# A change to a kernel

A Trainium2 kernel in Tile. Each change is traced through the code before it is run; then its result is given, and at the end why.

## The inputs

From the reference program:

~~~python
D_MODEL = 1024
BATCH = 1
SEQ = 512
DEPTH = 1
HEAD_DIM = D_MODEL // 16
RET_HEADS = 8
NSA_HEADS = 8
NSA_KV_GROUPS = 2
HEADS_PER_GROUP = NSA_HEADS // NSA_KV_GROUPS
RET_WIDTH = RET_HEADS * HEAD_DIM
NSA_WIDTH = NSA_HEADS * HEAD_DIM
MIX_WIDTH = RET_WIDTH + NSA_WIDTH
KV_WIDTH = NSA_KV_GROUPS * HEAD_DIM
RET_CHUNK = 128
RET_ROPE_BASE = 10000.0
NSA_ROPE_BASE = 500000.0
ROPE_DIM = HEAD_DIM // 4
CMP_BLOCK = 32
CMP_STRIDE = 16
CMP_HIDDEN = 256
SLC_BLOCK = 64
SLC_TOPK = 16
WINDOW = 512
NSA_QBLK = 64
NEG = -1e30
BIG = 1e9
EPS = 1e-6
SPLITS = (RET_WIDTH, RET_WIDTH, RET_WIDTH, RET_WIDTH, NSA_WIDTH, 6 * KV_WIDTH, 3 * NSA_HEADS, NSA_WIDTH)
PROJ_WIDTH = sum(SPLITS)
MLA_HEADS = 8
QK_NOPE = 64
QK_ROPE = 32
QK_HEAD = QK_NOPE + QK_ROPE
V_HEAD = 64
Q_LORA = 256
KV_LORA = 128
ROPE_THETA = 10000.0
Q_BLOCK = 128
RWKV_HEADS = 8
RWKV_HEAD = 64
RWKV_DIM = RWKV_HEADS * RWKV_HEAD
DECAY_LORA = 64
AAA_LORA = 64
GATE_LORA = 128
GN_EPS = 64e-5
PEER_HEADS = 8
TOPK = 16
def setup_inputs(seed=0):
    out = dict(first_inputs(seed))
    for name, value in second_inputs(seed + 1).items():
        if name != "x":
            out[name + "_2"] = value
    return out
def setup_inputs(seed=0):
    import zlib
    import numpy as np
    out = dict(_drawn_inputs(seed))
    spreads = {}
    factors = {'g_post': 3.475,
     'cmp_pe_k': 8.0,
     'cmp_w1_k': 3.345,
     'cmp_w2_k': 3.394,
     'cmp_pe_v': 8.0,
     'norm_mix_2': 5.172,
     'q_a_norm_2': 64.0,
     'w_uq_2': 19.383,
     'kv_a_norm_2': 64.0,
     'q_norm_2': 64.0,
     'k_norm_2': 64.0,
     'w_decay_up_2': 64.0,
     'w_aaa_up_2': 3.54,
     'aaa_base_2': 5.076,
     'k_k_2': 64.0,
     'k_a_2': 7.406,
     'r_k_2': 4.053,
     'ln_x_w_2': 64.0,
     'ln_x_b_2': 200.0,
     'norm_ffn_2': 37.6,
     'w_ukv_2': 4.844,
     'w_o_mla_2': 4.837,
     'decay_base_2': 8.0,
     'w_query_2': 8.0,
     'sub_keys1_2': 8.0,
     'sub_keys2_2': 8.0,
     'expert_down_2': 8.0,
     'expert_up_2': 8.0}
    for name, (base, spread) in spreads.items():
        noise = np.random.default_rng([zlib.crc32(name.encode()), seed]).standard_normal(out[name].shape)
        drawn = base * np.exp(spread * noise) if base else spread * noise
        out[name] = __import__('jax').numpy.asarray(drawn.astype(out[name].dtype))
    for name, factor in factors.items():
        out[name] = (out[name] * factor).astype(out[name].dtype)
    return out
~~~

## The kernel

This version passes the check below. Parts that the changes do not touch are left out, as marked.

~~~python
import math
from contextlib import ExitStack, contextmanager
import numpy as np
import concourse.bass as bass
import concourse.bacc as bacc
import concourse.tile as tile
from concourse import mybir
from concourse.bass_utils import run_bass_kernel_spmd
# ... lines 9 to 14 stand in the diff
OP = mybir.AluOpType
AX = mybir.AxisListType
PSUM = bass.MemoryType.PSUM
T = 512
D = 1024
NC8 = 8
TWO_PI = 2.0 * math.pi
def rope_rows(dh, rot, base, tile_rows=128):
    half = rot // 2
    inv = np.power(float(base), -np.arange(half) / half).astype(np.float32)
    col = np.zeros(tile_rows, np.float32)
# ... lines 26 to 34 left out
def shape_constants():
    c = {}
    c["ident"] = np.eye(128, dtype=np.float32)
    c["ones"] = np.ones((128, 128), np.float32)
    bd = np.zeros((128, 128), np.float32)
    bd[:64, :64] = 1.0
    bd[64:, 64:] = 1.0
    c["bd1"] = bd
    c["bd64"] = bd / 64.0
    inv_r, c["perm_r"] = rope_rows(64, 64, 10000.0)
    inv_n, c["perm_n"] = rope_rows(64, 16, 500000.0)
    inv_m, c["perm_m"] = rope_rows(32, 32, 10000.0)
    t = np.arange(512)
    cols = np.zeros((128, 8), np.float32)
    cols[:, 0], cols[:, 1], cols[:, 2] = inv_r, inv_n, inv_m
    cols[:, 3] = (np.arange(128) >= 31)
# ... lines 51 to 57 stand in the diff
        tt = b * 128 + np.arange(128)
        bias[b] = np.where(((16 * n + 31)[None, :] <= tt[:, None]) & (n < 31)[None, :], 0.0, -1e30)
# ... lines 60 to 66 stand in the diff
        off[k] = (o, o + c[k].shape[1])
        o += c[k].shape[1]
    h = np.arange(8)
    lg = np.log1p(-np.power(2.0, -5.0 - h))
    j = np.arange(128)
    i = np.arange(512)
# ... lines 73 to 79 stand in the diff
    m = [(s_ < t_) & same, (s_ <= t_) & same, (t_ % 2 == 1) & (s_ == t_ - 1)]
    for h in (2, 4, 8, 16, 32):
        m.append((s_ // (2 * h) == t_ // (2 * h)) & (s_ % (2 * h) >= h) & (t_ % (2 * h) < h))
    return np.stack(m, axis=1).astype(np.float32)
# ... lines 84 to 97 left out
    kc = w.shape[0] // 128
# ... lines 99 to 107 left out
def w_in_tiles():
    r = {}
    order = []
    def add(name, parts):
        r[name] = len(order)
        order.append(parts)
# ... lines 114 to 121 left out
    for nm, i in (("kc", 0), ("vc", 1), ("ks", 2), ("vs", 3), ("kw", 4), ("vw", 5)):
        add(nm, [(2560 + i * 128, 128)])
    for i in range(4):
        add(f"nq{i}", [(2048 + i * 64, 64), (2048 + (i + 4) * 64, 64)])
    add("ngl", [(3328, 24), (None, 104)])
# ... lines 127 to 138 stand in the diff
        self.tc, self.nc, self.a, self.off = tc, tc.nc, aps, off
        self.dbg = dbg
        self.ctx = ExitStack()
    def dump(self, name, ap):
        if self.dbg is not None and name in self.dbg:
            self.nc.sync.dma_start(self.dbg[name], ap)
    def pool(self, stack, name, bufs=1, space=None, side=None):
        kw = {}
        if space is not None:
            kw["space"] = space
        if side is not None:
            kw["side"] = side
        return stack.enter_context(self.tc.tile_pool(name=name, bufs=bufs, reuse_waits="tile", **kw))
    def banks(self, stack, **banks):
        self.bank, self.psp = banks, self.pool(stack, "psum", 1, PSUM)
    def ps(self, shape, name, tag="sm"):
        tag += self.s
        for t in (tag, "sm" + self.s, "pj"):
            if t in self.bank:
                break
        tag = t
        return self.psp.tile(shape, F32, name=name, tag=tag, bufs=self.bank[tag])
# ... lines 161 to 163 left out
        self.s, self.wp, self.rk = s, pool, rk
        with self.tc.high_priority(offset=n + 4000):
            yield
        self.s, self.wp, self.rk = old
    def split(self, hi, lo, src, eng=None):
        self.nc.scalar.activation(hi, src, AF.Copy)
        (eng or self.nc.vector).tensor_tensor(lo, src, hi, op=OP.subtract)
    def mm3(self, ps, parts):
        n = len(parts)
        for i, (wh, wl, xh, xl) in enumerate(parts):
            self.nc.tensor.matmul(ps, wh, xh, start=(i == 0), stop=False)
            self.nc.tensor.matmul(ps, wh, xl, start=False, stop=False)
            self.nc.tensor.matmul(ps, wl, xh, start=False, stop=(i == n - 1))
    def mm(self, ps, l, r, start=True, stop=True):
        self.nc.tensor.matmul(ps, l, r, start=start, stop=stop)
    def cst(self, name):
# ... lines 180 to 187 stand in the diff
    def sincos(self, pos, inv, sin_out, cos_out, wk):
        nc = self.nc
        ang = wk.tile([128, T], F32, name="ang")
        nc.vector.tensor_scalar(ang, pos, inv, None, op0=OP.mult)
        C1 = 6.28125
        rest = TWO_PI - C1
        C2 = float((np.array([rest], np.float32).view(np.uint32) & np.uint32(0xFFFFF000)).view(np.float32)[0])
        C3 = rest - C2
        M = 12582912.0
        for out, shift, add in ((sin_out, 0.0, 0.0), (cos_out, 0.25, math.pi / 2)):
            k = wk.tile([128, T], F32, name="k")
            nc.vector.tensor_scalar(k, ang, 1.0 / TWO_PI, shift, op0=OP.mult, op1=OP.add)
            nc.vector.tensor_scalar(k, k, M, None, op0=OP.add)
            nc.vector.tensor_scalar(k, k, M, None, op0=OP.subtract)
            r = wk.tile([128, T], F32, name="r")
            nc.vector.scalar_tensor_tensor(r, k, -C1, ang, op0=OP.mult, op1=OP.add)
            nc.vector.scalar_tensor_tensor(r, k, -C2, r, op0=OP.mult, op1=OP.add)
            nc.vector.scalar_tensor_tensor(r, k, -C3, r, op0=OP.mult, op1=OP.add)
            if add:
                nc.vector.tensor_scalar(r, r, add, None, op0=OP.add)
            nc.vector.tensor_scalar(r, r, math.pi, -math.pi, op0=OP.min, op1=OP.max)
            nc.scalar.activation(out, r, AF.Sin)
    def silu_cols(self, src, dst, wk):
        nc = self.nc
        th = wk.tile([128, 8], F32, name="sc_th", bufs=2)
        nc.scalar.activation(th, src, AF.Tanh, scale=0.5)
# ... lines 214 to 238 stand in the diff
            acc = ap.tile([128, 512], F32, name="ada_acc", bufs=1)
            for k in range(NC8):
                wt = ap.tile([128, 512], F32, name="ada_w", bufs=3)
# ... lines 242 to 263 left out
    def rms_T(self, sq_chunks, wk, r_out, fine=False):
# ... lines 265 to 267 left out
        ps = self.ps([128, n], "rms_ps")
# ... lines 269 to 271 left out
        nc.scalar.activation(ln, ps, AF.Ln, bias=self.col(4), scale=1.0 / D)
        nc.scalar.activation(r_out, ln, AF.Exp, scale=-0.5)
        if fine:
# ... lines 275 to 282 stand in the diff
            nc.scalar.activation(s, xt[c], AF.Square)
# ... lines 284 to 290 stand in the diff
            nc.vector.scalar_tensor_tensor(lo[:, c, :], t, shift[:, c:c + 1], hi[:, c, :], op0=OP.add, op1=OP.subtract)
    def ring(self, name):
        k, bufs = self.rk
        dt = F32 if name == "w_raw" else F32R
        return self.wp.tile([128, k, 128], dt, name=name + self.s, bufs=bufs[name == "w_raw"])
    def weights(self, bufs):
        self.wx = ExitStack()
# ... lines 298 to 308 stand in the diff
            ts = slice(i * n, i * n + n)
            self.mm3(o, [(wh[:, c, :m], wl[:, c, :m], hi[:, c, ts], lo[:, c, ts]) for c in range(kc)])
    def rope_T(self, q, perm, C, S, dests, wk):
        nc = self.nc
        ps = self.ps([128, T], "rope_ps")
        self.mm(ps, perm, q)
        t2 = wk.tile([128, T], F32, name="rope_t2", bufs=2)
        nc.vector.tensor_tensor(t2, ps, S, op=OP.mult)
        nc.vector.tensor_tensor(q, q, C, op=OP.mult)
        for out, rows in dests:
            nc.vector.tensor_tensor(out, q[rows, :], t2[rows, :], op=OP.add)
    def to_tokens(self, src, rows, dst):
        nc = self.nc
        ps = self.ps([128, 4, 128], "tt_ps", "tp")
# ... lines 323 to 334 stand in the diff
            e = wk.tile([128, T], F32, name="att_e", bufs=3)
            z = wk.tile([128, 1], F32, name="att_z", bufs=4)
            nc.scalar.activation(e[:, :n], ps[:, :n], AF.Exp, bias=nm, accum_out=z)
            rz = wk.tile([128, 1], F32, name="att_rz", bufs=4)
            nc.vector.reciprocal(rz, z)
            if gate is None:
                nc.vector.tensor_scalar(e[:, :n], e[:, :n], rz, None, op0=OP.mult)
            else:
                nc.vector.tensor_scalar(e[:, :n], e[:, :n], rz, gate(i), op0=OP.mult, op1=OP.mult)
            pt = self.ps([128, 4, 128], "att_pt", "tp")
            for j in range(i + 1):
                nc.tensor.transpose(pt[:, j, :], e[:, j * 128:(j + 1) * 128], self.cst("ident"))
            nc.scalar.activation(PT[:, 0:i + 1, i, :], pt[:, 0:i + 1, :], AF.Copy)
    def setup(self):
        nc, a = self.nc, self.a
        p = self.res = self.pool(self.ctx, "res")
        self.vec = p.tile([128, a["vecs"].shape[1]], F32, name="vecs")
# ... lines 352 to 358 stand in the diff
        nc.vector.tensor_copy(self.maskb, self.cst("negmask"))
        self.mod1 = p.tile([128, 24], F32, name="mod1")
        self.mod2 = p.tile([128, 48], F32, name="mod2")
        self.silu1 = p.tile([128, 8], F32, name="silu1")
        self.silu2 = p.tile([128, 8], F32, name="silu2")
        with self.tc.high_priority(offset=9000):
            self.silu_cols(self.v("c"), self.silu1, p)
        self.silu_cols(self.v("c2"), self.silu2, p)
        self.gs = [p.tile([128, 8], F32, name=f"gs{i}") for i in range(3)]
        self.gg = p.tile([128, 8], F32, name="gg1")
        self.s = ""
    def first(self):
        nc, a = self.nc, self.a
        I = self.cst("ident")
        order, idx = w_in_tiles()
        mod = self.mod1
        lo_, hi_, full = slice(0, 64), slice(64, 128), slice(0, 128)
# ... lines 376 to 378 left out
        mix = keep.tile([128, NC8, T], F32, name="mix")
        hid = ExitStack()
# ... lines 381 to 413 stand in the diff
            q = wk.tile([128, T], F32, name="q_raw", bufs=3)
            nc.scalar.activation(q, o, AF.Copy, scale=scale)
            return q
        ns = ExitStack()
        nk = self.pool(ns, "nsk")
        kcz = nk.tile([128, 64], F32, name="kcz")
# ... lines 420 to 435 stand in the diff
        nc.sync.dma_start(w2, a["cmp_w2"])
        hps = self.ps([128, 256], "hps", "o")
        for kv, nm in enumerate(("kc", "vc")):
# ... lines 439 to 441 left out
            for g in range(2):
                gr = slice(g * 64, g * 64 + 64)
                for par in range(2):
                    src = o[gr, :].rearrange("p (n m r) -> p r m n", m=8, r=2)
                    for half in range(2):
                        s_ = src[:, par, :, half:half + 31]
# ... lines 448 to 456 left out
                    self.mm(hps[r * 32:r * 32 + 32, :], zp[:, g, m, :], w1t[:, m % 4, :], m == 0, m == 15)
# ... lines 458 to 463 stand in the diff
        self.to_tokens(q, 32, gt)
        nc.vector.tensor_scalar(gt, gt, 1.0, 0.5, op0=OP.add, op1=OP.mult)
        th = cp.tile([128, 256], F32, name="c_th")
        nc.scalar.activation(th, hps, AF.Tanh, scale=0.5)
        hs = cp.tile([128, 256], F32, name="c_hs")
        nc.vector.scalar_tensor_tensor(hs, th, 1.0, hps, op0=OP.add, op1=OP.mult)
# ... lines 470 to 473 left out
        nc.scalar.activation(hT, htp, AF.Copy, scale=0.5)
# ... lines 475 to 477 left out
        kc = cp.tile([128, 64], F32, name="kc")
# ... lines 479 to 487 left out
        for g in range(2):
            gr = slice(g * 64, g * 64 + 64)
# ... lines 490 to 494 left out
        for g in range(2):
            vps = self.ps([128, 64], "vps")
            for c in range(2):
# ... lines 498 to 512 stand in the diff
            for p in range(4):
                self.mm(sc[:, 2 * p:2 * p + 2, :], nq[:, p, b * 128:(b + 1) * 128], kcz)
            s_ = cp.tile([128, 8, 32], F32, name="c_s", bufs=2)
# ... lines 516 to 529 left out
            nc.vector.tensor_tensor(P.rearrange("p g h n -> p h g n"), s_.rearrange("p (h g) n -> p h g n", g=2),
                                    z_.unsqueeze(3).to_broadcast([128, 4, 2, 32]), op=OP.mult)
            pt = self.ps([128, 2, 128], "c_pt", "tp")
# ... lines 533 to 539 stand in the diff
        self.banks(pz, pj=1, sm=2, o=1, smc=2, tpc=1, oc=1)
        n0 = self.tc.cur_priority
        for p in range(4):
# ... lines 543 to 547 left out
            self.rope_T(raw(f"rk{p}"), self.cst("perm_r"), *tab["r"], [(rk, full)], wk)
            rv = rp.tile([128, 4, 128], F32, name="rv", bufs=2)
            self.to_tokens(raw(f"rv{p}"), 128, rv)
# ... lines 551 to 558 stand in the diff
            for j in range(4):
                n = T - 128 * j
                for par in range(2):
                    sc = self.ps([128, T], "ret_s")
                    self.mm(sc[:, :n], rk[:, j * 128:(j + 1) * 128], qz[:, par, j * 128:])
# ... lines 564 to 570 stand in the diff
            nc.vector.tensor_tensor(oc, oc, mu, op=OP.subtract)
            sq = rp.tile([128, T], F32, name="ln_sq")
            nc.scalar.activation(sq, oc, AF.Square)
# ... lines 574 to 577 left out
            nc.scalar.activation(rs, var, AF.Ln, bias=self.col(5))
            nc.scalar.activation(rs, rs, AF.Exp, scale=-0.5)
            t = rp.tile([128, T], F32, name="ln_t")
# ... lines 581 to 587 stand in the diff
            elif p < 3:
                self.ada(a["w_ada2"], self.silu2, self.v("b_ada2"), self.mod2, (p - 1) * 1024, 1024, rp, nc.vector)
        nc.vector.scalar_tensor_tensor(self.gs[1], self.mod2[:, 8:16], 1.0, self.v("norm_mix"), op0=OP.add, op1=OP.mult)
        with self.ahead(self.tc.cur_priority - n0):
            for p in range(4):
                po = self.ps([128, T], "nsa_o", "o")
                for g in range(2):
                    h = p + 4 * g
                    gr = slice(g * 64, g * 64 + 64)
# ... lines 597 to 610 stand in the diff
        self.x_ctx = ExitStack()
        xp = self.pool(self.x_ctx, "x1", side="right")
# ... lines 613 to 621 stand in the diff
        W = []
# ... lines 623 to 636 stand in the diff
                nc.scalar.activation(s_, o, AF.Square)
                sq = [self.add_up(sq[0] if sq else None, s_)]
            r = op_.tile([128, H2], F32, name="y_r")
            self.rms_T(sq, op_, r, True)
            for c in range(NC8):
                t = op_.tile([128, H2], F32, name="nm_t", bufs=3)
                nc.vector.scalar_tensor_tensor(t, y[:, c, hs], self.gg[:, c:c + 1], r, op0=OP.mult, op1=OP.mult)
# ... lines 644 to 650 stand in the diff
        self.pz = pz
        self.dump("x1", x)
    def rms_rows(self, chunks, n, g, hi, lo, wk):
# ... lines 654 to 662 left out
        nc.scalar.activation(r, r, AF.Exp, scale=-0.5)
# ... lines 664 to 667 left out
    def second(self):
        nc, a = self.nc, self.a
        I = self.cst("ident")
        order, idx = w_in2_tiles()
        mod = self.mod2
        hx = self.hx
        hh, hl = self.h2
        self.weights((2, 2))
        def project(name):
            o = self.ps([128, T], "pj", "pj")
            self.proj(a["w_in2"][idx[name]], hh, hl, NC8, o)
            return o
# ... lines 680 to 691 left out
        twk = self.pool(tw, "tw2", side="right")
        posi = twk.tile([128, T], I32, name="posi")
        nc.sync.dma_start(posi, a["pos2"].to_broadcast([128, T]))
        pos = twk.tile([128, T], F32, name="pos")
# ... lines 696 to 699 left out
        pz = self.pz
        pz.close()
        self.banks(pz, pj=2, pjc=1, smc=3, tpc=1, oc=1)
# ... lines 703 to 705 left out
        KA = rw.tile([128, 4, T], F32, name="KA")
        V = rw.tile([128, 4, T], F32, name="V")
        PC = rw.tile([128, 4, 8], F32, name="PC")
        gx = ExitStack()
        gp = self.pool(gx, "gates", side="right")
        for s_ in shb:
# ... lines 712 to 714 left out
        def shifted(name, col, dst):
            o = project(name)
            s_ = shb[cnt[0] % 2]
            cnt[0] += 1
            nc.scalar.activation(s_[:, 1:T + 1], o, AF.Copy)
            d = shp.tile([128, T], F32, name="sh_d", bufs=2)
# ... lines 721 to 737 stand in the diff
        n0 = self.tc.cur_priority
        shifted("wdad", 12, wa)
        nc.scalar.activation(wa[0:64, :], wa[0:64, :], AF.Tanh)
        shifted("gd", 13, gd)
        nc.scalar.activation(gd, gd, AF.Tanh, scale=0.5)
# ... lines 743 to 756 left out
        qf = mp.tile([128, 8, T], F32, name="qf")
        kf = mp.tile([128, 8, T], F32, name="kf")
        vt = mp.tile([128, 4, T], F32, name="vt")
        u_ = self.pool(up, "mla_up")
        self.wp = u_
# ... lines 762 to 773 left out
        kr = raw[3]
        ms = self.ps([128, 4, 25], "ms", "o")
# ... lines 776 to 782 left out
        for i, (dst, col, c0, n) in enumerate(up_q):
            o = self.ps([128, T], "pj", "pj")
# ... lines 785 to 788 left out
            o = self.ps([128, T], "pj", "pj")
# ... lines 790 to 797 left out
            o = self.ps([128, T], "pj", "pj")
# ... lines 799 to 806 left out
        nc.scalar.activation(y0, y0, AF.Exp, scale=-0.5)
# ... lines 808 to 857 left out
        self.banks(pz, pj=2, smd=2, smc=2, tpc=1, oc=1)
        BE = self.pool(gx, "be", side="right").tile([128, 4, T], F32, name="BE")
# ... lines 860 to 934 left out
        with self.ahead(self.tc.cur_priority - n0):
            at = self.pool(ax, "mla_at")
            for p in range(4):
                po = self.ps([128, T], "mla_o", "o")
# ... lines 939 to 945 stand in the diff
                nc.scalar.activation(qf[:, 2 * p, :], po, AF.Copy)
        ax.close()
        px.close()
# ... lines 949 to 957 left out
        self.banks(pz, pj=1)
# ... lines 959 to 977 left out
        gh = fp.tile([128, 8], F32, name="gh2")
        nc.vector.tensor_scalar(gh, mod[:, 16:24], 0.5, None, op0=OP.mult)
        x2 = [t[:, i, :] for t in (V, KA) for i in range(4)]
# ... lines 981 to 1010 left out
        self.banks(pz2, ac=3, bc=3, sc=1)
# ... lines 1012 to 1014 left out
        cp = self.pool(cx, "core")
# ... lines 1016 to 1020 left out
        S = None
        for b in range(4):
# ... lines 1023 to 1111 left out
                    o = self.ps([128, 2, 2, 64], "gh", ab)
# ... lines 1113 to 1120 left out
            for c in range(2):
# ... lines 1122 to 1138 left out
                S = Sn
# ... lines 1140 to 1174 left out
        self.banks(pz2, pj=3, sm=3)
        nx = ExitStack()
        np_ = self.pool(nx, "norm3", side="right")
# ... lines 1178 to 1180 left out
        for _ in rest:
            pass
        half = lambda: self.ps([128, 256], "pj2", "pj")
# ... lines 1184 to 1190 stand in the diff
        rx.close()
        pz2.close()
    def third(self):
        nc, a = self.nc, self.a
        KS, ND = self.KS, self.ND
        NG = T - ND
        NJ = 128 * NG // 128
        mod = self.mod2
        I = self.cst("ident")
        st = ExitStack()
        keep = self.pool(st, "keep3")
        hh, hl = self.h2
        pz = self.pz
        def acts(i, out, eng=None):
# ... lines 1205 to 1207 left out
        g_d, ga_d = a["g_d"], a["ga_d"]
# ... lines 1209 to 1212 left out
        rp = self.pool(rx, "route")
        ap = self.pool(rx, "aside")
        pz.close()
        self.banks(pz, pj=2, pjc=2, smc=3, tpc=1)
        sk = rp.tile([128, 2, 128], F32, name="sk")
        nc.sync.dma_start(sk, a["sub_keys"])
        iota = rp.tile([128, 128], F32, name="iota")
# ... lines 1220 to 1236 left out
                o = self.ps([128, T], "pj", "pj")
# ... lines 1238 to 1294 left out
        nc.vector.tensor_tensor(gx, gx, gz.unsqueeze(2).to_broadcast([128, 32, 16]), op=OP.mult)
        ei = kp.tile([128, T], I32, name="ei")
        nc.vector.tensor_copy(ei, EI.rearrange("p b h k -> p (b h k)"))
        for s_ in range(2):
# ... lines 1299 to 1305 left out
        f1 = kp.tile([128, T], F32, name="f1")
# ... lines 1307 to 1309 left out
        TT = []
        for nm, src in (("i1", f1), ("i2", f2), ("gt", gx.rearrange("p b k -> p (b k)"))):
            tp = self.ps([128, 4, 128], "g_tp", "tp")
# ... lines 1313 to 1338 stand in the diff
        self.banks(pz, pj=2, sm=3, o=3)
        xp = self.pool(st, "exp")
        hps = [self.ps([128, 4, 128], "ht_ps", "sm") for _ in range(2)]
# ... lines 1342 to 1349 left out
        at = xp.tile([128, NJ], F32, name="at")
# ... lines 1351 to 1425 left out
def w_in2_tiles():
    r, order = {}, []
    def add(name, parts):
        r[name] = len(order)
        order.append(parts)
    add("qa0", [(0, 128)])
    add("qa1", [(128, 128)])
    add("kva", [(256, 128)])
    add("kr", [(384, 32)] * 4)
    for j, nm in enumerate("rkv"):
        for i in range(4):
            add(f"{nm}{i}", [(416 + j * 512 + i * 128, 128)])
    add("wdad", [(1952, 128)])
    add("gd", [(2080, 128)])
    for i in range(16):
# ... lines 1441 to 1447 stand in the diff
        a = np.asarray(a)
        n = a.size // 128
# ... lines 1450 to 1455 stand in the diff
    add("g_post", inp["g_post"])
    add("c2", inp["c_2"])
    add("b_ada2", inp["b_ada_2"])
    add("norm_mix", inp["norm_mix_2"])
    add("norm_ffn", inp["norm_ffn_2"])
    add("q_a_norm", inp["q_a_norm_2"])
    add("kv_a_norm", inp["kv_a_norm_2"])
    for nm in ("q_norm", "k_norm"):
        w = inp[nm + "_2"].reshape(96)
        add(nm, np.concatenate([w[:64]] * 2 + [w[64:]] * 4))
    for k in ("mu_shift", "decay_base", "aaa_base", "k_k", "k_a", "r_k", "ln_x_w", "ln_x_b"):
        add(k, inp[k + "_2"])
# ... lines 1468 to 1475 stand in the diff
    order, _ = w_in_tiles()
    d["w_in"] = tiles_of(g["w_in"][0], order)
    wo = g["w_out"][0]
# ... lines 1479 to 1490 left out
    order, _ = w_in2_tiles()
    d["w_in2"] = tiles_of(g["w_in_2"][0], order)
# ... lines 1493 to 1515 left out
    for name, shape in (("x1_d", (D, T)), ("x2_d", (D, T)), ("gb_d", (4, 128, 2, T)),
                        ("gate_d", (16, 128, T)), ("om_d", (8, 128, T)), ("g_d", (128, 128, Kernel.ND)), ("ga_d", (Kernel.KS, 128, Kernel.ND))):
        aps[name] = nc.dram_tensor(name, shape, F32).ap()
def kernel(**inputs):
    arrays, off = layout(inputs)
# ... lines 1521 to 1534 left out
~~~

## The check

Each version is built for the chip and then run in the instruction-level simulator with its race detector on. The run must end, and the outputs must be finite and agree with the reference within bounds. A version can fail by a data race, a semaphore race, a deadlock, NaN or inf, wrong values, a read of memory that it has not written, or a refusal by the build. The simulator fills memory that was never written with NaN and refuses most reads of bytes that still belong to an earlier tile. Tile gives a tile its slot at its first write; tiles of one tag take their slots in the order in which the code first writes them, while other ready work may be reordered; a deadlock over slots is found when the kernel is built.

## Change 1, to the kernel above

~~~diff
--- before.py
+++ after.py
@@ -9,6 +9,7 @@
 F32 = mybir.dt.float32
 F32R = mybir.dt.float32r
 BF = mybir.dt.bfloat16
+F16 = mybir.dt.float16
 I32 = mybir.dt.int32
 U32 = mybir.dt.uint32
 AF = mybir.ActivationFunctionType
@@ -51,7 +52,6 @@
     cols[:, 4] = 1e-6
     cols[:, 5] = 1e-5
     cols[:, 6] = 64e-5
-    c["cols"] = cols
     bias = np.zeros((4, 128, 32), np.float32)
     n = np.arange(32)
     for b in range(4):
@@ -60,7 +60,7 @@
     c["cmp_bias"] = np.ascontiguousarray(bias.transpose(1, 0, 2)).reshape(128, 128)
     q = np.arange(128)
     c["negmask"] = np.where(q[None, :] <= q[:, None], 0.0, -1e30).astype(np.float32)
-    names = ["ident", "ones", "bd1", "bd64", "perm_r", "perm_n", "perm_m", "cmp_bias", "negmask", "cols"]
+    names = ["ident", "ones", "bd1", "bd64", "perm_r", "perm_n", "perm_m", "cmp_bias", "negmask"]
     packed = np.concatenate([c[k] for k in names], axis=1)
     off, o = {}, 0
     for k in names:
@@ -73,7 +73,7 @@
     diff = i[None, :] - j[:, None]
     dec = np.where(diff[None] >= 0, np.exp(np.maximum(diff, 0)[None] * lg[:, None, None]), 0.0) / 8.0
     dec = np.ascontiguousarray(dec.transpose(1, 0, 2)).astype(np.float32)
-    return packed.astype(np.float32), off, dec
+    return packed.astype(np.float32), off, dec, cols
 def rwkv_constants():
     s_, t_ = np.arange(128)[:, None], np.arange(128)[None, :]
     same = (s_ // 64) == (t_ // 64)
@@ -127,12 +127,14 @@
     for i in range(4):
         add(f"ng{i}", [(3352 + i * 64, 64), (3352 + (i + 4) * 64, 64)])
     return order, r
+GSC = 32768.0
 MG = 3
+PRE = ("kc", "vc")
 MS = 2
 PL = ()
 class Kernel:
-    KS = 72
-    G1 = 4
+    KS = 84
+    G1 = 7
     G2 = 16
     ND = 448
     def __init__(self, tc, aps, off, dbg=None):
@@ -180,8 +182,8 @@
         s, e = self.off[name]
         return self.consts[:, s:e]
     def col(self, i):
-        s, _ = self.off["cols"]
-        return self.consts[:, s + i:s + i + 1]
+        s, _ = VEC["cols"]
+        return self.vec[:, s + i:s + i + 1]
     def v(self, name):
         s, e = VEC[name]
         return self.vec[:, s:e]
@@ -214,25 +216,24 @@
         t = wk.tile([128, 8], F32, name="sc_t", bufs=2)
         nc.vector.scalar_tensor_tensor(t, th, 1.0, src, op0=OP.add, op1=OP.mult)
         nc.vector.tensor_scalar(dst, t, 0.5, None, op0=OP.mult)
-    def ada_fast(self, w, s, b, mod, c0, n, row, wp):
+    def ada_fast(self, w, s, b, mod, c0, wp):
         nc = self.nc
-        R = n // 512
         ps = self.ps([128, 512], "ada_ps")
         for k in range(NC8):
-            for q in range(0, R, 2):
-                wt = wp.tile([128, 1024], F32, name="w_ada", bufs=8)
-                nc.sync.dma_start(wt, w[k * 128:(k + 1) * 128, c0 + q * 512:c0 + q * 512 + 1024])
-                for r in (q, q + 1):
-                    self.mm(ps[32 * r:32 * r + 1, :], s[:, k:k + 1], wt[:, (r - q) * 512:(r - q + 1) * 512],
-                            k == 0, k == NC8 - 1)
-        for r in range(R):
-            nc.scalar.activation(row[32 * r:32 * r + 1, :], ps[32 * r:32 * r + 1, :], AF.Copy)
+            wt = wp.tile([128, 2, 512], F32, name="w_ada", bufs=8)
+            nc.sync.dma_start(wt, w[k * 128:(k + 1) * 128, 0:2048].rearrange("p (j c) -> p j c", c=1024)[:, :, c0:c0 + 512])
+            for j in range(2):
+                r = 64 * (k % 2) + 32 * j
+                self.mm(ps[r:r + 32, :], s[:, k:k + 1].to_broadcast([128, 32]), wt[:, j, :], k < 2, k >= NC8 - 2)
+        row = wp.tile([128, 512], F32, name="ada_row")
+        nc.scalar.activation(row, ps, AF.Copy)
         pt = self.ps([128, 4, 128], "ada_pt", "tp")
         for k in range(4):
             nc.tensor.transpose(pt[:, k, :], row[:, k * 128:(k + 1) * 128], self.cst("ident"))
-        k0 = c0 // 128
-        cols = lambda t: t[:, k0:k0 + 4 * R].rearrange("p (r k) -> p r k", k=4)
-        nc.vector.tensor_tensor(cols(mod), pt.rearrange("p k (r x) -> p r k x", x=32)[:, :R, :, 0], cols(b), op=OP.add)
+        cols = lambda t: t[:, 0:16].rearrange("p (j k) -> p j k", k=8)[:, :, c0 // 128:c0 // 128 + 4]
+        pt = pt.rearrange("p k (r x) -> p r k x", x=32)[:, :, :, 0]
+        nc.vector.tensor_tensor(cols(mod), pt[:, 0:2], cols(b), op=OP.add)
+        nc.vector.tensor_tensor(cols(mod), pt[:, 2:4], cols(mod), op=OP.add)
     def ada(self, w, s, b, mod, c0, n, ap, eng, half=None):
         nc = self.nc
         for q in range(c0, c0 + n, 512):
@@ -275,8 +276,8 @@
             xe = wk.tile([128, n], F32, name="rms_xe")
             nc.vector.tensor_scalar(xe, ps, 1.0 / D, 1e-6, op0=OP.mult, op1=OP.add)
             self.newton(r_out, xe, ln)
-    def norm_mod(self, xt, gs, shift, hi, lo, wk, fine=False, added=False):
-        nc, n = self.nc, hi.shape[2]
+    def norm_r(self, xt, wk, fine=False, added=False):
+        nc, n = self.nc, xt[0].shape[1]
         sq = []
         for c in range(NC8):
             s = wk.tile([128, n], F32, name="nm_sq" if c or not added else "nm_acc", bufs=3)
@@ -284,7 +285,10 @@
             sq = [self.add_up(sq[0] if sq else None, s)] if added else sq + [s]
         r = wk.tile([128, n], F32, name="nm_r")
         self.rms_T(sq, wk, r, fine)
-        for c in range(NC8):
+        return r
+    def norm_mod(self, xt, gs, shift, hi, lo, wk, r, cs=range(NC8)):
+        nc, n = self.nc, hi.shape[2]
+        for c in cs:
             t = wk.tile([128, n], F32, name="nm_t", bufs=3)
             nc.vector.scalar_tensor_tensor(t, xt[c], gs[:, c:c + 1], r, op0=OP.mult, op1=OP.mult)
             nc.scalar.activation(hi[:, c, :], t, AF.Identity, bias=shift[:, c:c + 1])
@@ -298,11 +302,13 @@
         self.wp, self.rk = self.pool(self.wx, "w"), (8, bufs)
     def rings(self):
         return [self.ring(n) for n in ("w_raw", "w_hi", "w_lo")]
+    def load(self, w_dram, kc, eng=None):
+        w, wh, wl = self.rings()
+        self.nc.sync.dma_start(w[:, :kc, :], w_dram)
+        self.split(wh[:, :kc, :], wl[:, :kc, :], w[:, :kc, :], eng)
+        return wh, wl
     def proj(self, w_dram, hi, lo, kc, out_ps, m=128, eng=None):
-        nc = self.nc
-        w, wh, wl = self.rings()
-        nc.sync.dma_start(w[:, :kc, :], w_dram)
-        self.split(wh[:, :kc, :], wl[:, :kc, :], w[:, :kc, :], eng)
+        wh, wl = w_dram if isinstance(w_dram, tuple) else self.load(w_dram, kc, eng)
         outs = out_ps if isinstance(out_ps, list) else [out_ps]
         n = hi.shape[2] // len(outs)
         for i, o in enumerate(outs):
@@ -323,12 +329,14 @@
         for b in range(4):
             nc.tensor.transpose(ps[:, b, :rows], src[:rows, b * 128:(b + 1) * 128], self.cst("ident")[:rows, :rows])
         nc.scalar.activation(dst, ps[:, :, :rows], AF.Copy)
-    def attn_head(self, q_blk, k_all, gate, PT, wk):
+    def attn_head(self, qk, gate, PT, wk):
         nc = self.nc
         for i in range(4):
             n = 128 * (i + 1)
             ps = self.ps([128, T], "att_s")
-            self.mm(ps[:, :n], q_blk[:, i * 128:(i + 1) * 128], k_all[:, :n], True, False)
+            w = max(n, 256) if len(qk) > 1 else n
+            for j, (q, k) in enumerate(qk):
+                self.mm(ps[:, :w], q[:, i * 128:(i + 1) * 128], k[:, :w], j == 0, False)
             self.mm(ps[:, n - 128:n], self.identb, self.maskb, False, True)
             nm = wk.tile([128, 1], F32, name="att_nm", bufs=4)
             nc.vector.tensor_reduce(nm, ps[:, :n], AX.X, OP.max, negate=True)
@@ -352,7 +360,8 @@
         with self.tc.high_priority(offset=9000):
             nc.sync.dma_start(self.vec, a["vecs"])
         self.consts = p.tile([128, a["consts"].shape[1]], F32, name="consts")
-        nc.sync.dma_start(self.consts, a["consts"])
+        with self.tc.high_priority(offset=4500):
+            nc.sync.dma_start(self.consts, a["consts"])
         self.identb = p.tile([128, 128], BF, name="identb")
         nc.vector.tensor_copy(self.identb, self.cst("ident"))
         self.maskb = p.tile([128, 128], BF, name="maskb")
@@ -381,33 +390,39 @@
         hp = self.pool(hid, "h1")
         hh = hp.tile([128, NC8, T], F32R, name="hh")
         hl = hp.tile([128, NC8, T], F32R, name="hl")
-        row = hp.tile([128, 512], F32, name="ada_row")
-        nc.gpsimd.memset(row, 0.0)
-        tab = {}
-        for nm in ("r", "n"):
-            tab[nm] = tuple(hp.tile([128, T], F32, name=k + nm) for k in ("cos_", "sin_"))
+        tx = ExitStack()
+        tp = self.pool(tx, "tabn", side="right")
+        tab = {nm: tuple(p.tile([128, T], F32, name=k + nm) for k in ("cos_", "sin_")) for nm, p in (("r", hp), ("n", tp))}
         pz = ExitStack()
-        self.banks(pz, pj=2, sm=3, tp=1, o=2)
+        self.banks(pz, pj=3, sm=2, tp=1, o=2)
         tw = ExitStack()
         twk = self.pool(tw, "tw")
+        with self.tc.high_priority(offset=6000):
+            posi = twk.tile([128, T], I32, name="posi")
+            nc.sync.dma_start(posi, a["pos"].to_broadcast([128, T]))
+            pos = tp.tile([128, T], F32, name="pos")
+            nc.vector.tensor_copy(pos, posi)
+            self.sincos(pos, self.col(1), tab["n"][1], tab["n"][0], twk)
+        with self.tc.high_priority(offset=5000):
+            x = twk.tile([128, NC8, T], F32, name="x")
+            for c in range(0, NC8, 2):
+                nc.sync.dma_start(x[:, c:c + 2, :], a["xT"].rearrange("(c p) t -> p c t", p=128)[:, c:c + 2, :])
+            xs = [x[:, c, :] for c in range(NC8)]
+            r = self.norm_r(xs, twk, True, True)
         with self.tc.high_priority(offset=4000):
-            self.ada_fast(a["w_ada"], self.silu1, self.v("b_ada"), mod, 0, 2048, row, twk)
-        posi = twk.tile([128, T], I32, name="posi")
-        nc.sync.dma_start(posi, a["pos"].to_broadcast([128, T]))
-        x = twk.tile([128, NC8, T], F32, name="x")
-        for c in range(0, NC8, 2):
-            nc.sync.dma_start(x[:, c:c + 2, :], a["xT"].rearrange("(c p) t -> p c t", p=128)[:, c:c + 2, :])
-        nc.vector.scalar_tensor_tensor(self.gs[0], mod[:, 8:16], 1.0, self.v("g_pre"), op0=OP.add, op1=OP.mult)
-        self.norm_mod([x[:, c, :] for c in range(NC8)], self.gs[0], mod[:, 0:8], hh, hl, twk, True)
-        pos = twk.tile([128, T], F32, name="pos")
-        nc.vector.tensor_copy(pos, posi)
-        for nm, i in (("n", 1), ("r", 0)):
-            self.sincos(pos, self.col(i), tab[nm][1], tab[nm][0], twk)
+            self.ada_fast(a["w_ada"], self.silu1, self.v("b_ada"), mod, 0, twk)
+        loaded = {nm: self.load(a["w_in"][idx[nm]], NC8) for nm in PRE}
+        for c0 in (0, 4):
+            if c0:
+                self.ada_fast(a["w_ada"], self.silu1, self.v("b_ada"), mod, 512, twk)
+            cs = slice(c0, c0 + 4)
+            nc.vector.scalar_tensor_tensor(self.gs[0][:, cs], mod[:, 8 + c0:12 + c0], 1.0, self.v("g_pre")[:, cs], op0=OP.add, op1=OP.mult)
+            self.norm_mod(xs, self.gs[0], mod[:, 0:8], hh, hl, twk, r, range(c0, c0 + 4))
         tw.close()
         wk = self.pool(hid, "wk1")
         def project(name):
             o = self.ps([128, T], "pj", "pj")
-            self.proj(a["w_in"][idx[name]], hh, hl, NC8, o)
+            self.proj(loaded.get(name, a["w_in"][idx[name]]), hh, hl, NC8, o)
             return o
         def raw(name, scale=1.0):
             o = project(name)
@@ -420,16 +435,15 @@
         vcz = nk.tile([128, 2, 4, 64], F32, name="vcz")
         nc.gpsimd.memset(kcz, 0.0)
         nc.gpsimd.memset(vcz, 0.0)
-        kz = {nm: nk.tile([128, 2, T], F32, name="kz" + nm) for nm in "sw"}
+        qs = nk.tile([128, 8, T], F32R, name="qs")
+        kk = {nm: nk.tile([128, 2, T], F32R, name="kk" + nm) for nm in "sw"}
+        kl = {nm: nk.tile([128, T], F32R, name="kl" + nm) for nm in "sw"}
         vt = {nm: nk.tile([128, 4, 128], F32, name="vt" + nm) for nm in "sw"}
         gt = nk.tile([128, 4, 32], F32, name="gt")
-        nq = nk.tile([128, 4, T], F32, name="nq")
         pct = nk.tile([128, 2, T], F32, name="pct")
-        for nm in "sw":
-            nc.gpsimd.memset(kz[nm][hi_, 0, :], 0.0)
-            nc.gpsimd.memset(kz[nm][lo_, 1, :], 0.0)
         cx = ExitStack()
         cp = self.pool(cx, "cmp")
+        nq = cp.tile([128, 4, T], F32, name="nq")
         pe = cp.tile([128, 2, 2, 16], F32, name="pe")
         nc.sync.dma_start(pe, a["cmp_pe"])
         w2 = cp.tile([128, 2, 2, 128], F32, name="w2")
@@ -458,6 +472,8 @@
         for i in range(4):
             q = raw(f"nq{i}", 0.125)
             self.rope_T(q, self.cst("perm_n"), *tab["n"], [(nq[:, i, :], full)], wk)
+            for g, (own, other) in enumerate(((lo_, hi_), (hi_, lo_))):
+                self.split(qs[own, i + 4 * g, :], qs[other, i + 4 * g, :], nq[own, i, :])
         o = project("ngl")
         q = wk.tile([128, T], F32, name="q_raw", bufs=3)
         nc.scalar.activation(q[0:32, :], o[0:32, :], AF.Tanh, scale=0.5)
@@ -498,15 +514,14 @@
                 self.mm(vps, hx[:, c, g].rearrange("p r n -> p (r n)"), w2[:, 1, c, 0:64], c == 0, c == 1)
             for r in range(4):
                 nc.vector.tensor_copy(vcz[r * 32:r * 32 + 32, g, r, :], vps[r * 32:r * 32 + 32, :])
+        self.sincos(pos, self.col(0), tab["r"][1], tab["r"][0], cp)
         for nm in "sw":
             q = raw("k" + nm)
-            self.rope_T(q, self.cst("perm_n"), *tab["n"], [(kz[nm][lo_, 0, :], lo_), (kz[nm][hi_, 1, :], hi_)], wk)
+            self.rope_T(q, self.cst("perm_n"), *tab["n"], [(q, full)], wk)
+            for g, (own, other) in enumerate(((lo_, hi_), (hi_, lo_))):
+                self.split(kk[nm][own, g, :], kl[nm][own, :], q[own, :])
+                nc.scalar.activation(kk[nm][other, g, :], q[own, :], AF.Copy)
             self.to_tokens(raw("v" + nm), 128, vt[nm])
-        for p in range(4):
-            o = project(f"ng{p}")
-            th = wk.tile([128, T], F32, name="th", bufs=2)
-            nc.scalar.activation(th, o, AF.Tanh, scale=0.5)
-            nc.vector.scalar_tensor_tensor(mix[:, 4 + p, :], th, 1.0, o, op0=OP.add, op1=OP.mult)
         cb = self.cst("cmp_bias")
         for b in range(4):
             sc = self.ps([128, 8, 32], "cs")
@@ -533,7 +548,13 @@
             for g in range(2):
                 nc.tensor.transpose(pt[:, g, :], P[:, g].rearrange("p h n -> p (h n)"), I)
             nc.scalar.activation(pct[:, :, b * 128:(b + 1) * 128], pt, AF.Copy)
+        for p in range(4):
+            o = project(f"ng{p}")
+            th = wk.tile([128, T], F32, name="th", bufs=2)
+            nc.scalar.activation(th, o, AF.Tanh, scale=0.5)
+            nc.vector.scalar_tensor_tensor(mix[:, 4 + p, :], th, 1.0, o, op0=OP.add, op1=OP.mult)
         cx.close()
+        tx.close()
         rp = self.pool(ns, "ret")
         np_ = self.pool(ns, "nsa")
         pz.close()
@@ -551,8 +572,7 @@
             og = project(f"rg{p}")
             th = wk.tile([128, T], F32, name="th", bufs=2)
             nc.scalar.activation(th, og, AF.Tanh, scale=0.5)
-            sg = rp.tile([128, T], F32, name="sg", bufs=2)
-            nc.vector.scalar_tensor_tensor(sg, th, 1.0, og, op0=OP.add, op1=OP.mult)
+            nc.vector.scalar_tensor_tensor(mix[:, p, :], th, 1.0, og, op0=OP.add, op1=OP.mult)
             dec = rp.tile([128, 2, T], F32, name="dec", bufs=2)
             nc.sync.dma_start(dec, a["dec"][:, 2 * p:2 * p + 2, :])
             po = self.ps([128, T], "ret_o", "o")
@@ -564,7 +584,7 @@
                     P = rp.tile([128, T], F32, name="ret_P", bufs=3)
                     nc.vector.tensor_tensor(P[:, :n], sc[:, :n], dec[:, par, :n], op=OP.mult)
                     self.mm(po[par * 64:par * 64 + 64, j * 128:], rv[:, j, par * 64:par * 64 + 64], P[:, :n], j == 0, j == 3)
-            oc = rp.tile([128, T], F32, name="ln_o", bufs=2)
+            oc = rp.tile([128, T], F32, name="ln_o")
             nc.scalar.activation(oc, po, AF.Copy)
             mu = self.ps([128, T], "ln_mu")
             self.mm(mu, self.cst("bd64"), oc)
@@ -581,7 +601,7 @@
             nc.vector.tensor_scalar(sq, var, 1e-5, None, op0=OP.add)
             self.newton(rs, sq, t)
             nc.vector.scalar_tensor_tensor(t, oc, 0.5, rs, op0=OP.mult, op1=OP.mult)
-            nc.vector.tensor_tensor(mix[:, p, :], t, sg, op=OP.mult)
+            nc.vector.tensor_tensor(mix[:, p, :], t, mix[:, p, :], op=OP.mult)
             if p == 0:
                 self.ada(a["w_ada"], self.silu1, self.v("b_ada"), mod, 2048, 1024, rp, nc.vector)
                 nc.vector.tensor_tensor(self.gg, mod[:, 16:24], self.v("g_post"), op=OP.mult)
@@ -597,14 +617,12 @@
                     self.mm(po[gr, :], vcz[:, g, p, :], pct[:, g, :], True, False)
                     for ai, nm in ((1, "s"), (2, "w")):
                         PT = np_.tile([128, 4, 4, 128], F32, name="PT", bufs=2)
-                        self.attn_head(nq[:, p, :], kz[nm][:, g, :], lambda i: gt[:, i, h * 3 + ai:h * 3 + ai + 1], PT, np_)
+                        self.attn_head([(qs[:, h, :], kk[nm][:, g, :]), (qs[gr, h, :], kl[nm][gr, :])], lambda i: gt[:, i, h * 3 + ai:h * 3 + ai + 1], PT, np_)
                         for j in range(4):
                             self.mm(po[gr, j * 128:], vt[nm][:, j, gr], PT[:, j, j:, :], False, ai == 2 and j == 3)
                 nc.vector.scalar_tensor_tensor(mix[:, 4 + p, :], po, 0.5, mix[:, 4 + p, :], op0=OP.mult, op1=OP.mult)
         ns.close()
         hid.close()
-        pz.close()
-        self.banks(pz, pj=3, sm=3)
         self.hx = ExitStack()
         hp = self.pool(self.hx, "h2", side="right")
         self.h2 = [hp.tile([128, NC8, T], F32R, name=n) for n in ("hh2", "hl2")]
@@ -613,9 +631,10 @@
         x = self.x = xp.tile([128, NC8, T], F32, name="x1")
         nc.sync.dma_start(x, a["xT"].rearrange("(c p) t -> p c t", p=128))
         ow = ExitStack()
-        op_ = self.pool(ow, "ow")
-        mixh = op_.tile([128, NC8, T], F32R, name="mixh")
-        mixl = op_.tile([128, NC8, T], F32R, name="mixl")
+        ms = self.pool(ow, "mixs")
+        mixh = ms.tile([128, NC8, T], F32R, name="mixh")
+        mixl = ms.tile([128, NC8, T], F32R, name="mixl")
+        wa_, wb_, op_ = [self.pool(ow, n) for n in ("ow_a", "ow_b", "ow")]
         cs = (4, 5, 6, 7, 0, 1, 2, 3)
         for c in cs:
             self.split(mixh[:, c, :], mixl[:, c, :], mix[:, c, :])
@@ -623,14 +642,14 @@
         for m in range(8):
             w = self.ring("w_raw")
             nc.sync.dma_start(w, a["w_out"][m])
-            W.append([self.ring(n) if m < 2 else op_.tile([128, NC8, 128], F32R, name="o" + n, bufs=6) for n in ("w_hi", "w_lo")])
+            W.append([self.ring(n) if m < 2 else (wa_ if m < 4 else wb_).tile([128, NC8, 128], F32R, name="o" + n, bufs=2 if m < 4 else 4) for n in ("w_hi", "w_lo")])
             self.split(W[m][0], W[m][1], w)
         H2 = T // 2
         y = mix
         for hs in (slice(0, H2), slice(H2, T)):
             sq = []
             for m in range(8):
-                o = self.ps([128, H2], "pj", "pj")
+                o = self.ps([128, H2], "wo", ("smc", "tpc", "smc", "oc")[m % 4])
                 self.mm3(o, [(W[m][0][:, c, :], W[m][1][:, c, :], mixh[:, c, hs], mixl[:, c, hs]) for c in cs])
                 nc.scalar.activation(y[:, m, hs], o, AF.Copy)
                 s_ = op_.tile([128, H2], F32, name="nm_sq" if m else "y_acc", bufs=3 if m else 1)
@@ -644,7 +663,20 @@
                 eng = nc.gpsimd if c % 3 == 2 else nc.vector
                 eng.tensor_tensor(x[:, c, hs], x[:, c, hs], t, op=OP.add)
             nc.sync.dma_start(a["x1_d"].rearrange("(c p) t -> p c t", p=128)[:, :, hs], x[:, :, hs])
-            self.norm_mod([x[:, c, hs] for c in range(NC8)], self.gs[1], self.mod2[:, 0:8], self.h2[0][:, :, hs], self.h2[1][:, :, hs], op_)
+            xs = [x[:, c, hs] for c in range(NC8)]
+            self.norm_mod(xs, self.gs[1], self.mod2[:, 0:8], self.h2[0][:, :, hs], self.h2[1][:, :, hs], op_, self.norm_r(xs, op_))
+        _, idx = w_in2_tiles()
+        qw = []
+        for i, nm in enumerate(("qa0", "qa1", "kva", "kr")):
+            w = self.ring("w_raw")
+            nc.sync.dma_start(w, a["w_in2"][idx[nm]])
+            qw.append([self.ring(n) if i < 2 else wa_.tile([128, NC8, 128], F32R, name="o" + n, bufs=2) for n in ("w_hi", "w_lo")])
+            self.split(*qw[i], w)
+        self.qa = [self.ps([128, T], "qa", t) for t in ("o", "pj", "tpc", "oc")]
+        hh, hl = self.h2
+        for hs in (slice(0, H2), slice(H2, T)):
+            for (wh, wl), o in zip(qw, self.qa):
+                self.mm3(o[:, hs], [(wh[:, c, :], wl[:, c, :], hh[:, c, hs], hl[:, c, hs]) for c in range(NC8)])
         ow.close()
         keep_x.close()
         self.wx.close()
@@ -721,17 +753,7 @@
             nc.vector.tensor_tensor(d, s_[:, 0:T], s_[:, 1:T + 1], op=OP.subtract)
             nc.vector.scalar_tensor_tensor(dst, d, mu[:, col:col + 1], s_[:, 1:T + 1], op0=OP.mult, op1=OP.add)
         mlr = []
-        W = []
-        for nm in ("qa0", "qa1"):
-            w, wh, wl = self.rings()
-            nc.sync.dma_start(w, a["w_in2"][idx[nm]])
-            self.split(wh, wl, w)
-            W.append((wh, wl, self.ps([128, T], "pj", "pj")))
-        for hs in (slice(0, T // 2), slice(T // 2, T)):
-            for wh, wl, o in W:
-                self.mm3(o[:, hs], [(wh[:, c, :], wl[:, c, :], hh[:, c, hs], hl[:, c, hs]) for c in range(NC8)])
-        for nm in ("qa0", "qa1", "kva", "kr"):
-            o = project(nm) if nm[0] == "k" else W[len(mlr)][2]
+        for nm, o in zip(("qa0", "qa1", "kva", "kr"), self.qa):
             q = shp.tile([128, T], F32, name=nm)
             nc.scalar.activation(q, o, AF.Copy)
             mlr.append(q)
@@ -939,7 +961,7 @@
                 for par in range(2):
                     h = 2 * p + par
                     PT = at.tile([128, 4, 4, 128], F32, name="PT", bufs=2)
-                    self.attn_head(qf[0:96, h, :], kf[0:96, h, :], None, PT, at)
+                    self.attn_head([(qf[0:96, h, :], kf[0:96, h, :])], None, PT, at)
                     for j in range(4):
                         self.mm(po[par * 64:par * 64 + 64, j * 128:], vt[:, j, h * 64:(h + 1) * 64], PT[:, j, j:, :],
                                 j == 0, j == 3)
@@ -1184,7 +1206,8 @@
         for _ in more:
             pass
         for ts in (slice(0, 256), slice(256, T)):
-            self.norm_mod([t[:, ts] for t in x2], self.gs[2], mod[:, 24:32], hh[:, :, ts], hl[:, :, ts], np_, added=True)
+            xs = [t[:, ts] for t in x2]
+            self.norm_mod(xs, self.gs[2], mod[:, 24:32], hh[:, :, ts], hl[:, :, ts], np_, self.norm_r(xs, np_, added=True))
         nx.close()
         ox.close()
         gx.close()
@@ -1313,26 +1336,43 @@
             for b in range(4):
                 nc.tensor.transpose(tp[:, b, :], src[:, b * 128:(b + 1) * 128], I)
             t = rp.tile([128, T], F32, name="t_" + nm)
-            nc.scalar.activation(t, tp.rearrange("p b t -> p (b t)"), AF.Copy)
+            nc.scalar.activation(t, tp.rearrange("p b t -> p (b t)"), AF.Copy, scale=GSC if nm == "gt" else 1.0)
             TT.append(t)
+        gh = rp.tile([128, T], F16, name="gh")
+        nc.vector.tensor_copy(gh, TT[2])
+        gr = rp.tile([128, T], F32, name="gr")
+        nc.vector.tensor_tensor(gr, TT[2], gh, op=OP.subtract)
+        nc.vector.tensor_scalar(f1, gh, 2.0 ** -40, None, op0=OP.max)
+        nc.vector.reciprocal(f1, f1)
+        nc.vector.tensor_tensor(gr, gr, f1, op=OP.mult)
+        iota16 = rp.tile([128, 128], F16, name="iota16")
+        nc.vector.tensor_copy(iota16, iota)
         kx.close()
         gp = self.pool(rx, "spread")
+        VSH = (0, 5)
+        ASH = (1, 3, 5, 7, 9)
         for t0, TB in [(ND - ND % 128, ND % 128)] * (ND % 128 > 0) + [(t, 128) for t in range(0, ND - 127, 128)]:
-            stage = [gp.tile([128, 32, 128], F32, name="stage", bufs=6)[:, :, 0:TB] for _ in range(4)]
+            stage = [gp.tile([128, 64, 128], F32, name="stage", bufs=3)[:, :, 0:TB] for _ in range(2)]
             for q in range(0, TB, 4):
                 o = self.ps([128, 4, 128], "G", "sm")
                 for j in range(4):
                     t = t0 + q + j
-                    o1 = gp.tile([128, 128], F32, name="o1", bufs=8)
-                    eng = nc.vector if t % 10 in (0, 3, 6) else nc.gpsimd
-                    eng.tensor_scalar(o1, iota, TT[0][:, t:t + 1], None, op0=OP.is_equal)
-                    o2 = gp.tile([128, 128], F32, name="o2", bufs=8)
-                    nc.vector.tensor_scalar(o2, iota, TT[1][:, t:t + 1], TT[2][:, t:t + 1], op0=OP.is_equal, op1=OP.mult)
-                    self.mm(o[:, j, :], o2, o1)
-                for s_ in range(4):
-                    nc.scalar.activation(stage[s_][:, :, q:q + 4], o[:, :, 32 * s_:32 * s_ + 32].rearrange("p t i -> p i t"), AF.Copy)
-            for s_ in range(4):
-                nc.sync.dma_start(g_d[32 * s_:32 * s_ + 32, :, t0:t0 + TB].rearrange("i p t -> p i t"), stage[s_])
+                    o1 = gp.tile([128, 128], F16, name="o1", bufs=8)
+                    eng = nc.vector if t % 10 in VSH else nc.gpsimd
+                    eng.tensor_scalar(o1, iota16, TT[0][:, t:t + 1], None, op0=OP.is_equal)
+                    o2h, o2l = [gp.tile([128, 128], F16, name=n, bufs=8) for n in ("o2h", "o2l")]
+                    nc.vector.tensor_scalar(o2h, iota16, TT[1][:, t:t + 1], TT[2][:, t:t + 1], op0=OP.is_equal, op1=OP.mult)
+                    if t % 10 in ASH:
+                        nc.scalar.activation(o2l, o2h, AF.Copy, scale=gr[:, t:t + 1])
+                    else:
+                        nc.vector.tensor_scalar(o2l, o2h, gr[:, t:t + 1], None, op0=OP.mult)
+                    self.mm(o[:, j, :], o2h, o1, True, False)
+                    self.mm(o[:, j, :], o2l, o1, False, True)
+                for s_ in range(2):
+                    nc.scalar.activation(stage[s_][:, :, q:q + 4], o[:, :, 64 * s_:64 * s_ + 64].rearrange("p t i -> p i t"), AF.Copy,
+                                         scale=1.0 / GSC)
+            for s_ in range(2):
+                nc.sync.dma_start(g_d[64 * s_:64 * s_ + 64, :, t0:t0 + TB].rearrange("i p t -> p i t"), stage[s_])
         first.__exit__(None, None, None)
         rx.close()
         pz.close()
@@ -1441,7 +1481,7 @@
         add(f"gate{i}", [(2208 + i * 128, 128)])
     return order, r
 VEC = {}
-def pack_vecs(inp):
+def pack_vecs(inp, cols):
     parts, o = [], 0
     def add(name, a):
         nonlocal o
@@ -1450,6 +1490,7 @@
         parts.append(a.reshape(n, 128).T)
         VEC[name] = (o, o + n)
         o += n
+    add("cols", np.ascontiguousarray(cols.T))
     add("c", inp["c"])
     add("b_ada", inp["b_ada"])
     add("g_pre", inp["g_pre"])
@@ -1468,8 +1509,8 @@
     return np.ascontiguousarray(np.concatenate(parts, axis=1))
 def layout(inputs):
     g = {k: np.asarray(v) for k, v in inputs.items()}
-    consts, off, dec = shape_constants()
-    d = {"consts": consts, "dec": dec, "vecs": pack_vecs(g)}
+    consts, off, dec, cols = shape_constants()
+    d = {"consts": consts, "dec": dec, "vecs": pack_vecs(g, cols)}
     d["xT"] = np.ascontiguousarray(g["x"][0].T)
     d["pos"] = g["positions"].reshape(1, T)
     d["w_ada"] = g["w_ada"][0]
~~~

### Trace

1. Hunks in order.
- `F16` is added, and `cols` moves from `consts` into `vecs`.
- Constants: `GSC`, `PRE`, `KS` 72→84, `G1` 4→7.
- `ada_fast` is rewritten with four 32-partition output groups in one `ada_ps` bank.
- `norm_mod` is split into `norm_r` and `norm_mod`; `load` is split out of `proj`.
- `attn_head` takes a list of (q, k) pairs.
- `first`: new pool `tabn`, banks pj=3 sm=2 tp=1 o=2, preloaded `kc`/`vc` weights.
- F32R tiles `qs`, `kk`, `kl` replace `kz`; the `ng` loop moves; `sg` is folded into `mix`.
- The bank reset before `w_out` is removed; the `wo` and `qa` tiles use the retention banks; `qa` matmuls move into `first`.
- `third`: fp16 one-hot matmuls in hi and lo parts, and `stage` becomes 2×64.

2. `cols`. `add("cols", cols.T)` reshapes [8,128] to (8,128) and transposes, which restores [128,8]. `col(i)` reads `self.vec`, filled by the `vecs` DMA in `setup`. The layout holds.

3. `ada_fast` accumulation. Can one group's `start` clear another's bits? `r = 64*(k%2)+32*j` gives k=0 → 0, 32 and k=1 → 64, 96, both with start. k=2..7 add, with stop at k=6, 7. The Trainium skill, "PSUM — Partial Sum Buffer", states that `first_mm` clears bits only on the quadrants written, so the four groups are independent. All 128 rows are written, so `row` needs no memset. After the transposes, r=0,1 hold the even k for j=0,1 and r=2,3 the odd k. Both are added into `mod` columns j*8 + c0/128 + k: 0–3 and 8–11 for c0=0, then 4–7 and 12–15. `gs[0][:, 0:4]` reads `mod[:, 8:12]` and the shift reads 0–3, both written by the first call. Each add has one PSUM input. The stationary operand is a zero-step broadcast, which lies inside the step range stated for weight loads.

4. Preloaded weights. `loaded` holds two `w_hi` and two `w_lo` slots until `kc` and `vc` are projected. Those projections need `hh`, whose producers use no ring tile. The second `ada_fast` writes `ada_ps` (sm, 2 slots) and `ada_pt` (tp, 1 slot) after the first ones were read by `row` and the adds. The ring depth is set in lines left out.

5. `qs`, `kk`, `kl` values. For g=0, `qs[0:64]` holds hi and `qs[64:128]` holds lo; `kk[:,0]` holds k-hi in both halves. The first matmul gives qh·kh + ql·kh, and `qs[gr]`·`kl[gr]` adds qh·kl; g=1 mirrors this. All 128 partitions of `qs` and `kk` are written, and each half of `kl` by one g. In the `qs` `split`, the inputs `src` and `hi` both start at `own`, and only the output sits in the other half. `rope_T` with destination `q` runs mult then add in place on VectorE.

6. `attn_head` widths. For i=0: n=128, w=256. The start matmul writes columns 0:256, the second adds, and the mask adds to 0:128. Columns 128:256 are never read. For i=3, w=512, one bank.

7. `attn_head` row tiles. Do consecutive matmuls from different row positions hit one bank? For g=1 the sequence is K=128 from partition 0, K=64 from partition 64, then the K=128 mask matmul, all into `att_s`. The Trainium skill, "PSUM — Partial Sum Buffer", gives the collision for different row tiles of one tiling mode. Here only one K=64 matmul lies between two full-height ones, and those use rows 64–127 as well. Within one `att_s` tile, two row tiles of one mode never meet in the bank. How a detector classes a 128-row and a 64-row neighbour, the Trainium skill does not say; this stays a residual risk.

8. Pools. `tabn` opens on the right and closes at `tx.close()`, after the last reads of `pos` (the `r` sincos in `cp`) and `tab["n"]`. `tab["r"]` is written before `rope_T` in retention reads it. `nq` is last read by the `cs` matmuls and `split`, before `cx.close()`. `qs`, `kk` and `kl` take 16+8+4 = 28 KiB against 8+8 for the old `kz` and `nq`; `nq` stays during `cmp` only. The total cannot be formed from the printed lines.

9. PSUM banks after the removed reset. The set is pj=1, sm=2, o=1, smc=2, tpc=1, oc=1, eight banks. With `self.s == ""`, the tags "smc", "tpc" and "oc" match directly. Each `wo` tile is read by the Copy and the Square, then released.

10. `qa` slots. The tags are o, pj, tpc and oc, one slot each, first written after the last `ret_o`, `pj` and `wo` tiles of those tags. Could a held `qa` block something it needs? `rms_T` uses "sm", which no `qa` takes. The second half starts with `start=True` on columns 256:512 of the same bank. That clears the bits of the finished first half but not its data, so both halves are intact.

11. `qa` weights. `qw[0..1]` take ring slots held by W[0..1], and `qw[2..3]` take the `wa_` slots of W[2..3]. These are freed after the hs=1 matmuls, which do not depend on `qw`. `wb_` holds W[4..7] in four slots. No cycle forms.

12. `qa` lifetime. Is the pool still open when `qa` is read? `self.qa` comes from the pool on `pz`. `second` runs `pz = self.pz`, `pz.close()`, `self.banks(pz, pj=2, pjc=1, smc=3, tpc=1, oc=1)` at lines 700–702. The shown code continues through `KA`, `V`, `gates` and `shifted`, and at about line 723 the new loop issues `nc.scalar.activation(q, o, AF.Copy)` on each `o` of `self.qa`. The `pz` stored by `self.pz = pz` at the end of `first` is the stack that owns the retention banks, since the diff removes the only close between. No hunk touches lines 700–702. The four tiles are therefore read after their pool's context has exited, and a new eight-bank pool is open over the same PSUM. Before the change these tiles came from the new pool.

13. Consequence. The new pool's tiles get banks at their first write, and the first shown is `shifted("wdad")`, traced after the copies. If a tile's release counts every accessor, as `reuse_waits="tile"` suggests, the new writes wait for the copies and the data survives. If release is fixed at pool exit, the build refuses the read or the banks are reused unordered. The printed lines do not decide this, and the Trainium skill does not say. Program order has read before overwrite.

14. `third`. `o2h` is the one-hot times gate·32768, rounded to fp16, equal to `gh`; a gate up to 1 gives 32768, under 65504. `gr` = (g − gh)/max(gh, 2^-40) is finite, and `o2l` = gh·gr restores the remainder. When gh = 0, `o2l` = 0. `f1` is overwritten after its transpose and before `kx.close()`. Group j starts and stops before j+1 starts. `stage` is 3×32 KiB = 96 KiB as before, with two tiles per block on three slots. The loops over `KS` and the uses of `G1` are left out.

15. Weighing. The arithmetic, accumulation flags and slot orders close on printed lines. The riskiest access is the read of `self.qa` after `pz.close()`; it is traced before any shown write to the new pool, and every pool carries `reuse_waits="tile"`. Next come the mixed-height matmuls into `att_s` and SBUF space. None is a certain fault, so the forecast is a pass with low confidence, a build refusal being the likeliest alternative.

Verdict before the run: it passes the check (chance of passing: 52 in 100).

### Result

The version passed the check.

## Why change 1 passed

A near version deadlocked:

~~~text
DeadlockException: Deadlock detected!
Tile w_hi_3433 (needed by I-3435, InstActivation from kernel.py::171) is waiting for a slot of tag 'w_hi' (without tag= or offset=, a tile's tag is its name) of pool 'w' (bufs=2); all of that tag's slots are held by w_hi_3421, w_hi_3427.
Tile wo_3849 (needed by I-3850, InstMatmult from kernel.py::176) is waiting for a slot of tag 'tpc' of pool 'psum' (bufs=1); all of that tag's slots are held by wo_3611.
Tile r_4392 (needed by I-4393, InstTensorScalarPtr from kernel.py::205) is waiting for a slot of tag 'r' (without tag= or offset=, a tile's tag is its name) of pool 'tw2' (bufs=1); all of that tag's slots are held by r_4382.
[cut]
~~~

From that version to this one:

~~~diff
--- before.py
+++ after.py
@@ -635,5 +635,5 @@
         mixh = ms.tile([128, NC8, T], F32R, name="mixh")
         mixl = ms.tile([128, NC8, T], F32R, name="mixl")
-        op_ = self.pool(ow, "ow")
+        wa_, wb_, op_ = [self.pool(ow, n) for n in ("ow_a", "ow_b", "ow")]
         cs = (4, 5, 6, 7, 0, 1, 2, 3)
         for c in cs:
@@ -643,5 +643,5 @@
             w = self.ring("w_raw")
             nc.sync.dma_start(w, a["w_out"][m])
-            W.append([self.ring(n) if m < 3 else op_.tile([128, NC8, 128], F32R, name="o" + n, bufs=6) for n in ("w_hi", "w_lo")])
+            W.append([self.ring(n) if m < 2 else (wa_ if m < 4 else wb_).tile([128, NC8, 128], F32R, name="o" + n, bufs=2 if m < 4 else 4) for n in ("w_hi", "w_lo")])
             self.split(W[m][0], W[m][1], w)
         H2 = T // 2
@@ -666,12 +666,11 @@
             xs = [x[:, c, hs] for c in range(NC8)]
             self.norm_mod(xs, self.gs[1], self.mod2[:, 0:8], self.h2[0][:, :, hs], self.h2[1][:, :, hs], op_, self.norm_r(xs, op_))
-            if not hs.start:
-                _, idx = w_in2_tiles()
-                qw = []
-                for i, nm in enumerate(("qa0", "qa1", "kva", "kr")):
-                    w = self.ring("w_raw")
-                    nc.sync.dma_start(w, a["w_in2"][idx[nm]])
-                    qw.append([self.ring(n) if i < 2 else op_.tile([128, NC8, 128], F32R, name="o" + n, bufs=6) for n in ("w_hi", "w_lo")])
-                    self.split(*qw[i], w)
+        _, idx = w_in2_tiles()
+        qw = []
+        for i, nm in enumerate(("qa0", "qa1", "kva", "kr")):
+            w = self.ring("w_raw")
+            nc.sync.dma_start(w, a["w_in2"][idx[nm]])
+            qw.append([self.ring(n) if i < 2 else wa_.tile([128, NC8, 128], F32R, name="o" + n, bufs=2) for n in ("w_hi", "w_lo")])
+            self.split(*qw[i], w)
         self.qa = [self.ps([128, T], "qa", t) for t in ("o", "pj", "tpc", "oc")]
         hh, hl = self.h2
~~~

The tight place is the `w_out` stage. All eight `W[m]` are read in both `hs` halves, so each pair holds its slots until its second-half matmuls. The line `self.ring(n) if m < 2 else (wa_ if m < 4 else wb_).tile(...)` supplies 2 + 2 + 4 = 8 slots per hi and lo part. The ring depth, `bufs=2` for 'w_hi', comes from the message. The rule that tiles of one tag are first written in code order comes from the check's description.

The near version has `m < 3`, which puts three tiles on two slots. `w_hi_3433`, likely W[2], waits for `w_hi_3421` and `w_hi_3427`, likely W[0] and W[1], which the second half still reads.

- W[0]: its second-half `wo` has tag "smc" and must follow the first-half m=2 `wo`, which needs W[2].
- W[1]: its second-half `wo` (likely `wo_3849`, "tpc", one slot) waits for the first-half m=5 tile (likely `wo_3611`). That tile's Square writes `nm_sq` after m=2's Square, which again needs W[2].

The `r_4392` line is likely downstream. The `wo` tags and `nm_sq` stand unchanged in the passing version; they are safe there because no `W[m]` waits on a reader of another. A chip run: not run.

The trace in hindsight. The forecast was right. Step 11 came nearest to deciding it: it placed W[0..1] in the ring, W[2..3] in `wa_` and W[4..7] in `wb_`. It never compared `m < 2` with the ring depth, which step 4 noted as left out. 

Step 3 cleared the zero-step operand with a range given for Fast Weight Load, which excludes this fp32, 32-column weight. Step 13 rested on pool behaviour that the printed lines do not show, and step 15 ranked that doubt first. The pass settles, for build and simulator only, the `self.qa` read after `pz.close()`, the mixed-height `att_s` matmuls, the broadcast operand and SBUF space.

To carry over. When tiles are loaded once and read in every pass of a later loop, count them per tag and pool against `bufs`. One tile too many waits on a release that needs the last pass, which the write order of other tags can hold behind that same tile.
